# A change to a kernel

A Trainium2 kernel in Tile for eight cores. Each change is traced through the code before it is run; then its result is given, and at the end why.

## The inputs

From the reference program:

~~~python
D_MODEL = 2048
BATCH = 1
SEQ = 1024
DEPTH = 1
ATT_HEADS = 8
ATT_QK_DIM = 64
ATT_V_DIM = 2 * ATT_QK_DIM
D_ATT = ATT_HEADS * ATT_V_DIM
D_ATT_QK = ATT_HEADS * 2 * ATT_QK_DIM
Q_BLOCK = 128
D_SSM = D_MODEL // 2
SSM_GROUP = 16
SSM_GROUPS = D_SSM // SSM_GROUP
SSM_STATE = 64
DT_MIN = 1e-3
DT_MAX = 1e-1
IN_SIZES = (D_ATT_QK, D_ATT_QK, D_ATT, D_ATT, D_SSM, D_SSM, D_MODEL, D_MODEL)
N_IN = sum(IN_SIZES)
RMS_EPS = 1e-6
kernel_name = "hybrid_diffattn_s5_gated_block"
~~~

The reference program's inputs, by name, type and shape, before any split over the cores:

~~~text
x: bfloat16 [1, 1024, 2048]
ln_gain: bfloat16 [1, 2048]
w_in: bfloat16 [1, 2048, 10240]
q_norm_gain: bfloat16 [1, 64]
k_norm_gain: bfloat16 [1, 64]
lambda_q1: bfloat16 [1, 64]
lambda_k1: bfloat16 [1, 64]
lambda_q2: bfloat16 [1, 64]
lambda_k2: bfloat16 [1, 64]
subln_gain: bfloat16 [1, 128]
ssm_lambda_re: bfloat16 [1, 64, 64]
ssm_lambda_im: bfloat16 [1, 64, 64]
ssm_log_dt: bfloat16 [1, 64]
ssm_b_re: bfloat16 [1, 64, 64, 16]
ssm_b_im: bfloat16 [1, 64, 64, 16]
ssm_c_re: bfloat16 [1, 64, 16, 64]
ssm_c_im: bfloat16 [1, 64, 16, 64]
ssm_d: bfloat16 [1, 1024]
w_glu: bfloat16 [1, 1024, 1024]
b_glu: bfloat16 [1, 1024]
w_proj_att: bfloat16 [1, 1024, 2048]
w_proj_ssm: bfloat16 [1, 1024, 2048]
w_out: bfloat16 [1, 2048, 2048]
~~~

## The kernel

This version passes the check below.

~~~python
import math
import concourse.bass as bass
import concourse.tile as tile
from concourse import mybir
from concourse.libnrt import PhysicalAddress, get_dma_mask_from_physical
from concourse.libnrt_rust import logical_to_physical_core_id
from concourse.masks import make_identity
F32 = mybir.dt.float32
BF = mybir.dt.bfloat16
H16 = mybir.dt.float16
AF = mybir.ActivationFunctionType
OP = mybir.AluOpType
AX = mybir.AxisListType
P = 128
GROUPS = [list(range(8))]
EPS = 1e-6
GLU_AT = 8
def input_shard_spec():
    E = ("core_a", "core_b", "hbm")
    return {
        "x": (None, E, None),
        "ssm_lambda_re": (None, E, None),
        "ssm_lambda_im": (None, E, None),
        "ssm_log_dt": (None, E),
        "ssm_b_re": (None, E, None, None),
        "ssm_b_im": (None, E, None, None),
        "ssm_c_re": (None, E, None, None),
        "ssm_c_im": (None, E, None, None),
        "ssm_d": (None, E),
        "w_glu": (None, None, E),
        "b_glu": (None, E),
        "w_proj_att": (None, None, E),
        "w_proj_ssm": (None, None, E),
    }
def kernel(tc, ins, outs):
    nc = tc.nc
    V, S, G, T, SY = nc.vector, nc.scalar, nc.gpsimd, nc.tensor, nc.sync
    x, w_in, w_out = ins["x"], ins["w_in"], ins["w_out"]
    out = outs[0]
    from contextlib import ExitStack
    es = ExitStack()
    with es:
        per = es.enter_context(tc.sbuf_pool(name="per", bufs=1))
        rot = es.enter_context(tc.sbuf_pool(name="rot", bufs=2))
        dram = es.enter_context(tc.tile_pool(name="dram", bufs=1, space=bass.MemoryType.DRAM))
        psum = es.enter_context(tc.psum_pool(name="psum", bufs=2))
        def mm_ps(shape, dt=F32):
            return psum.tile(shape, dt, name="mm", tag="mm")
        def tr_ps(shape, dt, i):
            return psum.tile(shape, dt, name="tr%d" % i, tag="tr%d" % i, bufs=1)
        def s_ps(shape, dt, i):
            return psum.tile(shape, dt, name="s%d" % i, tag="s%d" % i, bufs=1)
        wp = es.enter_context(tc.sbuf_pool(name="wp", bufs=1, side="right"))
        wuz = wp.tile([P, 2, 16, 128], BF, name="wuz", tag="wuz")
        wu, wz = wuz[:, 0], wuz[:, 1]
        wga = wp.tile([P, 16, 256], BF, name="wga", tag="wga")
        wq = wp.tile([P, 16, 512], BF, name="wq", tag="wq")
        wgs = wp.tile([P, 16, 256], BF, name="wgs", tag="wgs")
        xTs = [wp.tile([P, 8, 4, P], H16, name="xT%d" % i, tag="xT%d" % i) for i in range(4)]
        def xm(kt, h):
            return xTs[kt // 4][:, h * 4:(h + 1) * 4, kt % 4, :]
        def xb(kt, b):
            return xTs[kt // 4][:, b, kt % 4, :]
        def load_w(dst, base, width, col=0):
            src = w_in[0, :, bass.ds(pid * width + base, width)].rearrange("(k p) c -> p k c", p=P)
            return SY.dma_start(out=dst[:, :, col:col + width], in_=src)
        def load_wu(half):
            src = w_in[0, half * 1024:(half + 1) * 1024, bass.ds(pid * 128 + 4096, 128)]
            return SY.dma_start(out=wu[:, half * 8:half * 8 + 8, :], in_=src.rearrange("(k p) c -> p k c", p=P))
        def load_wga(q):
            src = w_in[0, q * 512:(q + 1) * 512, bass.ds(pid * 256 + 6144, 256)]
            return SY.dma_start(out=wga[:, q * 4:q * 4 + 4, :], in_=src.rearrange("(k p) c -> p k c", p=P))
        tmp_es = ExitStack()
        sp = tmp_es.enter_context(tc.sbuf_pool(name="sp", bufs=1))
        sp2 = sp
        own = per.tile([P, 4, 2048], BF, name="own", tag="g1")
        xo, sqj = own[:, 0, :], own[:, 3, :]
        ho = own[:, 1, :].bitcast(H16)
        hT = own[:, 2, :].bitcast(H16).rearrange("p (k t) -> p k t", t=P)
        man_es = ExitStack()
        man_es.enter_context(tc.manual_schedule(engines={
            mybir.EngineType.PE, mybir.EngineType.Pool, mybir.EngineType.Activation,
            mybir.EngineType.DVE, mybir.EngineType.SP}))
        for q in range(4):
            SY.dma_start(out=xo[:, q * 512:(q + 1) * 512], in_=x[0, :, q * 512:(q + 1) * 512])
        gain_b = sp.tile([16, P], BF, name="gain_b")
        SY.dma_start(out=gain_b[:], in_=ins["ln_gain"][0].rearrange("(k p) -> k p", p=P))
        pid = SY.partition_id()
        par = sp.tile([P, 2, 4], BF, name="par")
        ldt = sp.tile([P, 4], BF, name="ldt")
        ident = per.tile([P, P], F32, name="ident")
        id_h = per.tile([P, P], H16, name="id_h")
        id_b = per.tile([P, P], BF, name="id_b")
        mhalf = per.tile([P, 4], F32, name="mhalf")
        io9 = sp.tile([P, 9], F32, name="io9")
        io24 = sp.tile([P, 24], F32, name="io24")
        CP = sp.tile([P, 2, 4, 2, 144], BF, name="CP")
        WP = sp.tile([P, 2, 4, 2, 128], BF, name="WP")
        TP = sp.tile([P, 8, 128], BF, name="TP")
        mask = per.tile([P, P], BF, name="mask")
        bri = sp.tile([P, 2, 4, 16], BF, name="bri")
        cnat = sp.tile([P, 2, 2, 64], BF, name="cnat")
        dsk = sp.tile([16, 8, 16], BF, name="dsk")
        lam4 = sp.tile([P, 4, 64], BF, name="lam4")
        qkg_b = per.tile([P, 4], BF, name="qkg_b")
        wglu = per.tile([P, 8, 128], BF, name="wglu")
        load_wu(0)
        load_wga(0)
        def load_att_small():
          for i, n in enumerate(("q_norm_gain", "k_norm_gain")):
            for c in range(2):
                SY.dma_start(out=qkg_b[c * 64:(c + 1) * 64, i:i + 1], in_=ins[n][0].unsqueeze(1))
          SY.dma_start(out=qkg_b[:, 2:3], in_=ins["subln_gain"][0].unsqueeze(1))
          SY.dma_start(out=qkg_b[:, 3:4], in_=ins["b_glu"][0].unsqueeze(1))
          for i, n in enumerate(("lambda_q1", "lambda_k1", "lambda_q2", "lambda_k2")):
            SY.dma_start(out=lam4[:, i, :], in_=ins[n][0].partition_broadcast(P))
        V.memset(mhalf[:], -0.5)
        make_identity(nc, ident[:])
        G.tensor_copy(id_b[:], ident[:])
        G.tensor_copy(id_h[:], ident[:])
        G.iota(io9[:], [[1, 9]], base=0, channel_multiplier=0, allow_small_or_imprecise_dtypes=True)
        G.iota(io24[:, 0:16], [[8, 16]], base=0, channel_multiplier=0, allow_small_or_imprecise_dtypes=True)
        G.iota(io24[:, 16:24], [[1, 8]], base=1, channel_multiplier=0, allow_small_or_imprecise_dtypes=True)
        for i, n in enumerate(("ssm_lambda_re", "ssm_lambda_im")):
            G.dma_start(out=par[:, i, :], in_=ins[n][0].rearrange("(j g) p -> (g p) j", g=2))
        for g2 in range(2):
            G.dma_start(
                out=ldt[g2 * 64:(g2 + 1) * 64, :],
                in_=ins["ssm_log_dt"][0].rearrange("(j g) -> g j", g=2)[g2].partition_broadcast(64),
            )
        gain = per.tile([P, 16], F32, name="gain")
        ss4 = per.tile([P, 4], F32, name="ss4")
        rs1 = per.tile([P, 1], F32, name="rs1")
        u_bf = sp.tile([P, 8, 128], BF, name="u_bf", tag="uy")
        S.activation(rs1[:], mhalf[:, 0:1], AF.Sqrt, scale=-1.0)
        def qs(q):
            return slice(q * 512, (q + 1) * 512)
        for q in range(4):
            if q % 2:
                S.activation(sqj[:, qs(q)], xo[:, qs(q)], AF.Square, accum_out=ss4[:, q:q + 1])
            else:
                V.scalar_tensor_tensor(sqj[:, qs(q)], xo[:, qs(q)], 1.0, xo[:, qs(q)], OP.mult, OP.mult,
                                       accum_out=ss4[:, q:q + 1])
        gps = tr_ps([P, 16], BF, 0)
        T.transpose(gps[:], gain_b[:], id_b[0:16, 0:16])
        V.tensor_reduce(rs1[:], ss4[:], AX.X, OP.add)
        V.tensor_scalar(rs1[:], rs1[:], 1.0 / 2048, EPS, OP.mult, OP.add)
        V.reciprocal(rs1[:], rs1[:])
        S.activation(rs1[:], rs1[:], AF.Sqrt)
        V.tensor_copy(gain[:], gps[:])
        for q in range(4):
            if q % 2:
                S.activation(ho[:, qs(q)], xo[:, qs(q)], AF.Copy, scale=rs1[:, 0:1])
            else:
                V.tensor_scalar(ho[:, qs(q)], xo[:, qs(q)], rs1[:, 0:1], None, OP.mult)
        pcs = [(0, 1), (1, 2), (2, 4), (4, 8), (8, 12), (12, 16)]
        hps = [mm_ps([P, 1, P], H16), mm_ps([P, 1, P], H16), tr_ps([P, 2, P], H16, 1), tr_ps([P, 4, P], H16, 0),
               s_ps([P, 4, P], H16, 0), s_ps([P, 4, P], H16, 1)]
        with tc.collective(replica_groups=GROUPS, shared_outs=[t[:] for t in xTs], sems=6, stream="x") as cc:
            incs, trigs, evs = [], [], []
            def dst(q):
                k0, k1 = pcs[q]
                return xTs[k0 // 4][:, :, k0 % 4:k0 % 4 + k1 - k0, :].rearrange("p r k t -> p r (k t)")
            for q, (k0, k1) in enumerate(pcs):
                for kt in range(k0, k1):
                    T.transpose(hps[q][:, kt - k0, :], ho[:, kt * P:(kt + 1) * P], id_h[:])
                for kt in range(k0, k1):
                    if q % 2:
                        ev = S.activation(hT[:, kt, :], hps[q][:, kt - k0, :], AF.Copy, scale=gain[:, kt:kt + 1])
                    else:
                        ev = V.tensor_scalar(hT[:, kt, :], hps[q][:, kt - k0, :], gain[:, kt:kt + 1], None, OP.mult)
                evs.append(ev)
                incs.append(cc.remote_dma_broadcast_einops(
                    dst(q), hT[:, k0:k1, :].rearrange("p k t -> p (k t)"),
                    remote_sem=cc.sems[q], repeat="R p f -> S p R f"))
                trigs.append(cc.last_trigger)
            for q in range(6):
                cc.wait_inc(cc.sems[q], incs[q], acquire=[dst(q)])
        def after(ins, trigger):
            tc.add_manual_dep(
                ins.ins, trigger.ins.name,
                mybir.DependencyInfo(mybir.DependencyClass.Sync, mybir.DependencyReason.DATA),
                reason="bulk load behind the gather")
            return ins
        after(load_wu(1), evs[0])
        load_wga(1)
        for q in (2, 3):
            after(load_wga(q), trigs[4])
        for i, n in enumerate(("ssm_b_re", "ssm_b_im")):
            SY.dma_start(out=bri[:, i], in_=ins[n][0].rearrange("(j g) p c -> (g p) j c", g=2))
        for i, n in enumerate(("ssm_c_re", "ssm_c_im")):
            SY.dma_start(out=cnat[:, i], in_=ins[n][0].rearrange("g c p -> (g c) p").unsqueeze(1).to_broadcast([P, 2, 64]))
        SY.dma_start(out=dsk[:], in_=ins["ssm_d"][0].rearrange("(g c) -> g c", g=8).partition_broadcast(16))
        load_w(wz, 5120, 128)
        load_w(wq, 0, 128)
        G.memset(CP[:], 0.0)
        G.memset(WP[:], 0.0)
        G.memset(TP[:], 0.0)
        G.memset(mask[:], 0.0)
        G.affine_select(mask[:], mask[:], [[-1, P]], OP.is_ge, -1.0e30, base=0, channel_multiplier=1)
        def small(w=1, dt=F32, name="sm"):
            return rot.tile([P, w], dt, name=name, tag=name, bufs=8)
        TAGS = {"w_m": "TB", "ca_m": "TC", "rm": "TA", "rm2": "TB",
                "bt": "TC", "zz": "TA", "ysb": "TA", "gs2": "TB", "rm3": "TC", "rm4": "TB",
                "kern": "uy", "CA": "cx", "X": "cx", "rt": "dec", "dec": "dec"}
        def st(shape, dt=F32, name=None):
            if name in TAGS:
                return sp2.tile(shape, dt, name=name, tag=TAGS[name])
            return sp2.tile(shape, dt, name=name)
        MAGIC = 12582912.0
        C1, C2 = 6.28125, 0.0019350051879882812
        C3 = 2 * math.pi - C1 - C2
        def reduce_angle(t, shape, name):
            k = st(shape, name=name + "_k")
            V.tensor_scalar(k[:], t[:], 1.0 / (2 * math.pi), MAGIC, OP.mult, OP.add)
            V.tensor_scalar(k[:], k[:], -MAGIC, None, OP.add)
            for c in (C1, C2, C3):
                V.scalar_tensor_tensor(t[:], k[:], -c, t[:], OP.mult, OP.add)
            V.tensor_scalar(t[:], t[:], math.pi, -math.pi, OP.min, OP.max)
        lr, li = st([P, 4], name="lr"), st([P, 4], name="li")
        V.tensor_copy(lr[:], par[:, 0])
        V.tensor_copy(li[:], par[:, 1])
        dt_ = st([P, 4], name="dt_")
        S.activation(dt_[:], ldt[:], AF.Exp)
        a = st([P, 4], name="a")
        V.tensor_tensor(a[:], lr[:], dt_[:], OP.mult)
        th = st([P, 4], name="th")
        V.tensor_tensor(th[:], li[:], dt_[:], OP.mult)
        al = st([P, 4, 9], name="al")
        io9b = io9[:].unsqueeze(1).to_broadcast([P, 4, 9])
        V.tensor_tensor(al[:], io9b, a[:].unsqueeze(2).to_broadcast([P, 4, 9]), OP.mult)
        acl = st([P, 4], name="acl")
        V.tensor_scalar(acl[:], a[:], 1.0, -1.0, OP.min, OP.max)
        E9 = st([P, 4, 9], name="E9")
        S.activation(E9[:], al[:], AF.Exp)
        tnh = st([P, 4], name="tnh")
        S.activation(tnh[:], acl[:], AF.Tanh, scale=0.5)
        reduce_angle(th, [P, 4], "th")
        ang = st([P, 2, 4, 9], name="ang")
        V.tensor_tensor(ang[:, 0], io9b, th[:].unsqueeze(2).to_broadcast([P, 4, 9]), OP.mult)
        V.tensor_scalar(ang[:, 1], ang[:, 0], math.pi / 2, None, OP.add)
        reduce_angle(ang, [P, 2, 4, 9], "ang")
        sc9 = st([P, 2, 4, 9], name="sc9")
        shf = st([P, 4], name="shf")
        phi = ang[:, 0, :, 8]
        angc = st([P, 2, 4, 24], name="angc")
        V.tensor_tensor(angc[:, 0], io24[:].unsqueeze(1).to_broadcast([P, 4, 24]),
                        phi.unsqueeze(2).to_broadcast([P, 4, 24]), OP.mult)
        V.tensor_scalar(angc[:, 1], angc[:, 0], math.pi / 2, None, OP.add)
        reduce_angle(angc, [P, 2, 4, 24], "angc")
        scc = st([P, 2, 4, 24], name="scc")
        CT = st([P, 2, 4, 16], name="CT")
        S.activation(scc[:], angc[:], AF.Sin)
        S.activation(sc9[:], ang[:], AF.Sin)
        S.activation(shf[:], th[:], AF.Sin, scale=0.5)
        ups = [mm_ps([P, 512]), mm_ps([P, 512])]
        gas = [s_ps([P, 2, 512], F32, i) for i in range(2)]
        thg = [per.tile([P, 2, 1024], H16, name="thg%d" % gi, tag="tg%d" % gi) for gi in range(2)]
        def acc(ps, w, mcol, h, q, kts=None):
            for kt in kts or range(q * 4, q * 4 + 4):
                T.matmul(ps, w[:, kt, mcol * P:(mcol + 1) * P], xm(kt, h), start=(kt == 0), stop=(kt == 15))
        def acc_u(q, kts=None):
            for h in range(2):
                acc(ups[h][:], wu, 0, h, q, kts)
        def acc_ga(q, kts=None):
            for m_ in range(2):
                for h in range(2):
                    acc(gas[m_][:, h, :], wga, m_, h, q, kts)
        for k0, k1 in pcs[:3]:
            acc_u(0, range(k0, k1))
            acc_ga(0, range(k0, k1))
        acc_u(1)
        acc_u(2)
        acc_ga(1)
        acc_u(3)
        for h in range(2):
            S.activation(u_bf[:, :, h * 64:(h + 1) * 64], ups[h][:].rearrange("p (n t) -> p t n", t=8), AF.Copy)
        ud = dram.tile([8, P, 128], BF, name="ud")
        SY.dma_start(out=ud[:].rearrange("t q n -> q t n"), in_=u_bf[:])
        load_w(wq, 1024, 128, col=128)
        U = sp.tile([P, 8, 128], BF, name="U")
        for t in range(8):
            l = 7 - t
            SY.dma_start(out=U[l * 16:(l + 1) * 16], in_=ud[t].rearrange("(g c) n -> c g n", c=16))
        load_w(wq, 2048, 128, col=256)
        load_w(wq, 3072, 128, col=384)
        load_att_small()
        load_w(wgs, 8192, 256)
        SY.dma_start(out=wglu[:], in_=ins["w_glu"][0].rearrange("(r p) c -> p r c", p=P))
        rotc = st([P, 2, 4, 128], name="rotc")
        rsh = [P, 4, 16, 8]
        def hi(i):
            return scc[:, i, :, 0:16].unsqueeze(3).to_broadcast(rsh)
        def lo(i):
            return scc[:, i, :, 16:24].unsqueeze(2).to_broadcast(rsh)
        rv = rotc[:].rearrange("p r j (a b) -> p r j a b", b=8)
        rt = st([P, 4, 128], name="rt")
        rt4 = rt[:].rearrange("p j (a b) -> p j a b", b=8)
        G.tensor_tensor(rv[:, 0], hi(0), lo(1), OP.mult)
        G.tensor_tensor(rt4, hi(1), lo(0), OP.mult)
        G.tensor_tensor(rotc[:, 0], rotc[:, 0], rt[:], OP.add)
        G.tensor_tensor(rv[:, 1], hi(1), lo(1), OP.mult)
        G.tensor_tensor(rt4, hi(0), lo(0), OP.mult)
        G.tensor_tensor(rotc[:, 1], rotc[:, 1], rt[:], OP.subtract)
        A9 = st([P, 2, 4, 9], name="A9")
        V.tensor_tensor(A9[:, 0], E9[:], sc9[:, 1], OP.mult)
        V.tensor_tensor(A9[:, 1], E9[:], sc9[:, 0], OP.mult)
        em1 = st([P, 4], name="em1")
        V.tensor_scalar(em1[:], E9[:, :, 1], -1.0, None, OP.add)
        om = st([P, 4], name="om")
        V.tensor_scalar(om[:], tnh[:], -1.0, 1.0, OP.mult, OP.add)
        V.reciprocal(om[:], om[:])
        V.scalar_tensor_tensor(om[:], tnh[:], 2.0, om[:], OP.mult, OP.mult)
        inr = st([P, 4], name="inr")
        V.tensor_tensor(inr[:], acl[:], a[:], OP.is_equal)
        V.tensor_tensor(om[:], om[:], em1[:], OP.subtract)
        V.tensor_tensor(om[:], om[:], inr[:], OP.mult)
        V.tensor_tensor(em1[:], em1[:], om[:], OP.add)
        nr = st([P, 4], name="nr")
        V.tensor_tensor(nr[:], em1[:], sc9[:, 1, :, 1], OP.mult)
        V.tensor_tensor(shf[:], shf[:], shf[:], OP.mult)
        V.scalar_tensor_tensor(nr[:], shf[:], -2.0, nr[:], OP.mult, OP.add)
        ni = A9[:, 1, :, 1]
        den, t4 = st([P, 4], name="den"), st([P, 4], name="t4")
        V.tensor_tensor(den[:], lr[:], lr[:], OP.mult)
        V.tensor_tensor(t4[:], li[:], li[:], OP.mult)
        V.tensor_tensor(den[:], den[:], t4[:], OP.add)
        V.reciprocal(den[:], den[:])
        co = st([P, 2, 4], name="co")
        V.tensor_tensor(co[:, 0], nr[:], lr[:], OP.mult)
        V.tensor_tensor(t4[:], ni, li[:], OP.mult)
        V.tensor_tensor(co[:, 0], co[:, 0], t4[:], OP.add)
        V.tensor_tensor(co[:, 1], ni, lr[:], OP.mult)
        V.tensor_tensor(t4[:], nr[:], li[:], OP.mult)
        V.tensor_tensor(co[:, 1], co[:, 1], t4[:], OP.subtract)
        V.tensor_tensor(co[:, 0], co[:, 0], den[:], OP.mult)
        V.tensor_tensor(co[:, 1], co[:, 1], den[:], OP.mult)
        def cmul(dst, ar, ai, br, bi, shape, nm, neg_im=False, dst2=None):
            m = st([P, 2] + shape, name=nm + "_m")
            V.tensor_tensor(m[:, 0], ar, br, OP.mult)
            V.tensor_tensor(m[:, 1], ai, bi, OP.mult)
            V.tensor_tensor(dst[:, 0], m[:, 0], m[:, 1], OP.subtract)
            V.tensor_tensor(m[:, 0], ar, bi, OP.mult)
            V.tensor_tensor(m[:, 1], ai, br, OP.mult)
            if neg_im:
                V.scalar_tensor_tensor(dst[:, 1], m[:, 0], -1.0, m[:, 1], OP.mult, OP.subtract)
            else:
                V.tensor_tensor(dst[:, 1], m[:, 0], m[:, 1], OP.add)
        def bc_c(ap, n):
            return ap.unsqueeze(2).to_broadcast([P, 4, n])
        Bb = st([P, 2, 4, 16], name="Bb")
        cmul(Bb, bc_c(co[:, 0], 16), bc_c(co[:, 1], 16), bri[:, 0], bri[:, 1], [4, 16], "bb")
        Bbf = st([P, 2, 4, 16], BF, name="Bbf")
        V.tensor_copy(Bbf[:], Bb[:])
        W = st([P, 2, 4, 8, 16], BF, name="W")
        sh8 = [P, 4, 8, 16]
        cmul(W,
             A9[:, 0, :, 0:8].unsqueeze(3).to_broadcast(sh8), A9[:, 1, :, 0:8].unsqueeze(3).to_broadcast(sh8),
             Bb[:, 0].unsqueeze(2).to_broadcast(sh8), Bb[:, 1].unsqueeze(2).to_broadcast(sh8),
             [4, 8, 16], "w")
        def ga_rest(m_):
            for q in range(2, 4):
                for h in range(2):
                    acc(gas[m_][:, h, :], wga, m_, h, q)
            S.activation(thg[0][:, m_, :], gas[m_][:].rearrange("p h t -> p (h t)"), AF.Tanh, scale=0.5)
        ga_rest(0)
        cps = [tr_ps([P, P], BF, i) for i in range(2)]
        for i in range(2):
            T.transpose(cps[i][:], cnat[:, i].rearrange("q d p -> q (d p)"), id_b[:])
        for i in range(2):
            pv = cps[i][:].rearrange("q (j g c) -> q g j c", g=2, c=16)
            for g2 in range(2):
                V.tensor_copy(CT[g2 * 64:(g2 + 1) * 64, i], pv[g2 * 64:(g2 + 1) * 64, g2])
        CA = st([P, 2, 4, 9, 16], BF, name="CA")
        sh9 = [P, 4, 9, 16]
        cmul(CA,
             A9[:, 0].unsqueeze(3).to_broadcast(sh9), A9[:, 1].unsqueeze(3).to_broadcast(sh9),
             CT[:, 0].unsqueeze(2).to_broadcast(sh9), CT[:, 1].unsqueeze(2).to_broadcast(sh9),
             [4, 9, 16], "ca", neg_im=True)
        for g2 in range(2):
            sl = slice(g2 * 64, (g2 + 1) * 64)
            for ri in range(2):
                V.tensor_copy(CP[sl, ri, :, g2, :], CA[sl, ri].rearrange("q j l c -> q j (l c)"))
        y2 = per.tile([P, 8, 128], BF, name="y2")
        y2s = sp.tile([P, 1024], BF, name="y2s", tag="uy")
        yd = dram.tile([8, P, 128], BF, name="yd")
        ssd = {}
        def ssm_b():
            bre = s_ps([P, 2, 4, 128], F32, 1)
            for ri in range(2):
                for j in range(4):
                    for g2 in range(2):
                        T.matmul(bre[:, ri, j, :], WP[:, ri, j, g2, :], U[:, 2 * j + g2, :],
                                 start=(g2 == 0), stop=(g2 == 1))
            sn, cs = rotc[:, 0], rotc[:, 1]
            m = st([P, 2, 4, 128], name="rm")
            bt = st([P, 2, 4, 128], name="bt")
            V.tensor_tensor(m[:, 0], bre[:, 0], cs, OP.mult)
            V.tensor_tensor(m[:, 1], bre[:, 1], sn, OP.mult)
            V.tensor_tensor(bt[:, 0], m[:, 0], m[:, 1], OP.add)
            m2 = st([P, 2, 4, 128], name="rm2")
            V.tensor_tensor(m2[:, 0], bre[:, 1], cs, OP.mult)
            V.tensor_tensor(m2[:, 1], bre[:, 0], sn, OP.mult)
            V.tensor_tensor(bt[:, 1], m2[:, 0], m2[:, 1], OP.subtract)
            dec = st([P, 4, 128], name="dec")
            V.tensor_copy(dec[:], E9[:, :, 8].unsqueeze(2).to_broadcast([P, 4, 128]))
            V.memset(dec[:, :, 0:1], 0.0)
            z = st([P, 2, 4, 128], name="zz")
            for ri in range(2):
                V.tensor_tensor_scan(z[:, ri].rearrange("p j n -> p (j n)"), dec[:].rearrange("p j n -> p (j n)"),
                                     bt[:, ri].rearrange("p j n -> p (j n)"), 0.0, OP.mult, OP.add)
            m3 = st([P, 2, 4, 128], name="rm3")
            m4 = st([P, 2, 4, 128], name="rm4")
            X = st([P, 2, 4, 128], BF, name="X")
            V.memset(X[:, :, :, 0:1], 0.0)
            V.tensor_tensor(m3[:, 0], z[:, 0], cs, OP.mult)
            V.tensor_tensor(m3[:, 1], z[:, 1], sn, OP.mult)
            V.tensor_tensor(X[:, 0, :, 1:128], m3[:, 0, :, 0:127], m3[:, 1, :, 0:127], OP.subtract)
            G.tensor_tensor(m4[:, 0], z[:, 0], sn, OP.mult)
            G.tensor_tensor(m4[:, 1], z[:, 1], cs, OP.mult)
            G.tensor_tensor(X[:, 1, :, 1:128], m4[:, 0, :, 0:127], m4[:, 1, :, 0:127], OP.add)
            ssd["X"] = X
        def ssm_y():
            X = ssd["X"]
            yps = s_ps([P, 8, 128], F32, 0)
            for j in range(4):
                for g2 in range(2):
                    g = 2 * j + g2
                    T.matmul(yps[:, g, :], TP[:, g, :], U[:, g, :], start=True, stop=False)
                    T.matmul(yps[:, g, :], CP[:, 0, j, g2, 16:144], X[:, 0, j, :], start=False, stop=False)
                    T.matmul(yps[:, g, :], CP[:, 1, j, g2, 16:144], X[:, 1, j, :], start=False, stop=True)
            ysb = st([P, 1024], name="ysb")
            S.copy(ysb[:], yps[:].rearrange("p g n -> p (g n)"))
            yf = ysb[:]
            s2 = st([P, 1024], name="gs2")
            for hh in range(2):
                cs_ = slice(hh * 512, (hh + 1) * 512)
                S.activation(s2[:, cs_], yf[:, cs_], AF.Square)
                V.tensor_scalar(s2[:, cs_], s2[:, cs_], 0.044715, 1.0, OP.mult, OP.add)
                V.tensor_tensor(s2[:, cs_], s2[:, cs_], yf[:, cs_], OP.mult)
                S.activation(s2[:, cs_], s2[:, cs_], AF.Tanh, scale=math.sqrt(2.0 / math.pi))
                V.scalar_tensor_tensor(y2s[:, cs_], s2[:, cs_], 1.0, yf[:, cs_], OP.add, OP.mult)
            for t in range(8):
                SY.dma_start(out=yd[t].rearrange("(g c) n -> c g n", c=16),
                             in_=y2s[t * 16:(t + 1) * 16, :].rearrange("c (g n) -> c g n", g=8))
            SY.dma_start(out=y2[:], in_=yd[:].rearrange("t q n -> q t n"))
        zps = []
        def do_z(h):
            ps = tr_ps([P, 512], F32, 1 - h)
            for q in range(4):
                acc(ps[:], wz, 0, h, q)
            zps.append(ps)
        ga_rest(1)
        ps = tr_ps([P, 8, P], BF, 0)
        for ri in range(2):
            for j in range(4):
                T.transpose(ps[:, ri * 4 + j, :], W[:, ri, j].rearrange("q l c -> q (l c)"), id_b[:])
        for g2 in range(2):
            V.tensor_copy(
                WP[:].rearrange("q r j g p -> q (r j) g p")[:, :, g2, g2 * 64:(g2 + 1) * 64],
                ps[:, :, g2 * 64:(g2 + 1) * 64])
        kps = s_ps([16, 8, 128], F32, 0)
        for j in range(4):
            for g2 in range(2):
                g = 2 * j + g2
                T.matmul(kps[:, g, :], Bbf[:, 0, j, :], CP[:, 0, j, g2, 0:128], start=True, stop=False)
                T.matmul(kps[:, g, :], Bbf[:, 1, j, :], CP[:, 1, j, g2, 0:128], start=False, stop=True)
        dd = st([16, 8, 16], name="dd")
        V.tensor_tensor(dd[:], dsk[:], ident[0:16, 0:16].unsqueeze(1).to_broadcast([16, 8, 16]), OP.mult)
        kern = st([16, 8, 128], BF, name="kern")
        V.tensor_copy(kern[:, :, 16:128], kps[:, :, 16:128])
        V.tensor_tensor(kern[:, :, 0:16], kps[:, :, 0:16], dd[:], OP.add)
        for l in range(8):
            ti = 7 - l
            SY.dma_start(
                out=TP[l * 16:(l + 1) * 16, :, ti * 16:128], in_=kern[:, :, 0:(8 - ti) * 16])
        do_z(0)
        ssm_b()
        do_z(1)
        szs = per.tile([P, 1024], BF, name="szs")
        for h in range(2):
            tz = rot.tile([P, 512], F32, name="tz2", tag="tzs")
            S.activation(tz[:], zps[h][:], AF.Tanh, scale=0.5)
            V.scalar_tensor_tensor(szs[:, h * 512:(h + 1) * 512], tz[:], 1.0, zps[h][:], OP.add, OP.mult)
        lpr = sp.tile([P, 2, 64], F32, name="lpr")
        V.tensor_tensor(lpr[:], lam4[:, 0:4:2, :], lam4[:, 1:4:2, :], OP.mult)
        lsum = sp.tile([P, 2], F32, name="lsum")
        V.tensor_reduce(lsum[:], lpr[:], AX.X, OP.add)
        lex = sp.tile([P, 2], F32, name="lex")
        S.activation(lex[:], lsum[:], AF.Exp)
        nlam = per.tile([P, 1], F32, name="nlam")
        V.scalar_tensor_tensor(nlam[:], lex[:, 1:2], -0.2, lex[:, 0:1], OP.add, OP.subtract)
        qkg = per.tile([P, 4], F32, name="qkg")
        V.tensor_scalar(qkg[:, 0:1], qkg_b[:, 0:1], 0.125, None, OP.mult)
        V.tensor_copy(qkg[:, 1:2], qkg_b[:, 1:2])
        V.tensor_scalar(qkg[:, 2:3], qkg_b[:, 2:3], 0.4, None, OP.mult)
        V.tensor_scalar(qkg[:, 3:4], qkg_b[:, 3:4], 0.5, None, OP.mult)
        man_es.close()
        pe_es = ExitStack()
        pe_es.enter_context(tc.manual_schedule(engines={mybir.EngineType.PE, mybir.EngineType.Pool}))
        qT = per.tile([P, 1024], H16, name="qT")
        kT = per.tile([P, 1024], H16, name="kT")
        vsb = per.tile([P, 8, P], BF, name="vsb")
        sza = per.tile([P, 8, P], BF, name="sza")
        yattT = per.tile([P, 1024], BF, name="yattT")
        qps, qks = {}, {}
        def q_mm(b, half):
            if half == 0:
                qps[b] = mm_ps([P, 512])
            ps = qps[b]
            for kt in range(half * 8, half * 8 + 8):
                T.matmul(ps[:], xb(kt, b), wq[:, kt, :], start=(kt == 0), stop=(kt == 15))
        qrs = {}
        def q_ev1(b):
            ps = qps[b]
            sq = rot.tile([P, 256], F32, name="sq", tag="sq")
            S.activation(sq[:], ps[:, 0:256], AF.Square)
            ss = small(4, name="qss")
            V.tensor_reduce(ss[:], sq[:].rearrange("p (a d) -> p a d", d=64), AX.X, OP.add)
            ms = small(4, name="qms")
            V.tensor_scalar(ms[:], ss[:], 1.0 / 64, EPS, OP.mult, OP.add)
            qrs[b] = rs = small(4, name="qrs")
            G.tensor_tensor(rs[:], ms[:], mhalf[:, 0:4], OP.pow)
        def q_ev2(b):
            ps = qps[b]
            S.copy(vsb[:, b, :], ps[:, 256:384])
            tz = rot.tile([P, P], F32, name="tz", tag="tz")
            S.activation(tz[:], ps[:, 384:512], AF.Tanh, scale=0.5)
            qk = qks[b] = rot.tile([P, 256], H16, name="qk", tag="qk")
            V.tensor_tensor(qk[:].rearrange("p (a d) -> p a d", d=64),
                            ps[:, 0:256].rearrange("p (a d) -> p a d", d=64),
                            qrs[b][:].unsqueeze(2).to_broadcast([P, 4, 64]), OP.mult)
            V.scalar_tensor_tensor(sza[:, b, :], tz[:], 1.0, ps[:, 384:512], OP.add, OP.mult)
        def k_tr(b):
            tp = tr_ps([P, 2, P], H16, 0)
            qk = qks[b]
            T.transpose(tp[:, 0, :], qk[:, 0:128], id_h[:])
            T.transpose(tp[:, 1, :], qk[:, 128:256], id_h[:])
            S.activation(qT[:, b * P:(b + 1) * P], tp[:, 0, :], AF.Copy, scale=qkg[:, 0:1])
            if b == 0:
                S.activation(kT[:, 0:P], tp[:, 1, :], AF.Copy, scale=qkg[:, 1:2])
                return
            V.tensor_scalar(kT[:, b * P:(b + 1) * P], tp[:, 1, :], qkg[:, 1:2], None, OP.mult)
        att = {}
        def a_qk(i):
            nk = (i + 1) * P
            dc = i * P // 512
            spss = []
            for c in range(2):
                sps = s_ps([P, 1024], F32, c)
                T.matmul(sps[:, i * P:(i + 1) * P], id_b[:], mask[:], start=True, stop=False, skip_group_check=True)
                spss.append(sps)
            for n0 in range(0, nk, 512):
                n1 = min(n0 + 512, nk)
                for c in range(2):
                    sl = slice(c * 64, (c + 1) * 64)
                    T.matmul(spss[c][:, n0:n1], qT[sl, i * P:(i + 1) * P], kT[sl, n0:n1],
                             start=(n0 // 512 != dc), stop=True, skip_group_check=True)
            nms = []
            for c in range(2):
                nm = small(1, name="nm")
                V.tensor_reduce(nm[:], spss[c][:, 0:nk], AX.X, OP.max, negate=True)
                nms.append(nm)
            att[i] = (spss, nms)
        def a_exp(i):
            nk = (i + 1) * P
            spss, nms = att[i]
            pr, ls = [], []
            for c in range(2):
                p_ = rot.tile([P, 1024], BF, name="p%d" % c, tag="p%d" % c)
                l_ = small(1, name="l%d" % c)
                S.activation(p_[:, 0:nk], spss[c][:, 0:nk], AF.Exp, bias=nms[c][:, 0:1], accum_out=l_[:])
                pr.append(p_)
                ls.append(l_)
            att[i] = (pr, ls)
        def a_cc(i):
            pr, ls = att[i]
            r1 = small(1, name="r1")
            V.reciprocal(r1[:], ls[1][:])
            cc = small(1, name="cc")
            V.scalar_tensor_tensor(cc[:], r1[:], nlam[:, 0:1], ls[0][:], OP.mult, OP.mult)
            e2 = small(1, name="e2")
            V.scalar_tensor_tensor(e2[:], ls[0][:], EPS, ls[0][:], OP.mult, OP.mult)
            att[i] = (pr, cc, e2)
        def a_wd(i):
            nk = (i + 1) * P
            pr, cc, e2 = att[i]
            wd = pr[0]
            V.scalar_tensor_tensor(wd[:, 0:nk], pr[1][:, 0:nk], cc[:, 0:1], pr[0][:, 0:nk], OP.mult, OP.add)
            att[i] = (wd, e2)
        def b_tr(i):
            wd, e2 = att[i]
            wt_ps = tr_ps([P, 8, P], BF, 0)
            for kb in range(i + 1):
                T.transpose(wt_ps[:, kb, :], wd[:, kb * P:(kb + 1) * P], id_b[:])
            wT = rot.tile([P, 8, P], BF, name="wT", tag="wT")
            S.copy(wT[:, 0:i + 1, :], wt_ps[:, 0:i + 1, :])
            att[i] = (wT, e2)
        def c_pv(i):
            wT, e2 = att[i]
            o = tr_ps([P, P], F32, 1)
            for kb in range(i + 1):
                T.matmul(o[:], wT[:, kb, :], vsb[:, kb, :], start=(kb == 0), stop=(kb == i))
            sq = rot.tile([P, P], F32, name="osq", tag="osq")
            ss = small(1, name="oss")
            S.activation(sq[:], o[:], AF.Square, accum_out=ss[:])
            att[i] = (o, ss, e2)
        def c_ms(i):
            o, ss, e2 = att[i]
            ms = small(1, name="oms")
            V.scalar_tensor_tensor(ms[:], ss[:], 1.0 / 128, e2[:], OP.mult, OP.add)
            rs = small(1, name="ors")
            G.tensor_tensor(rs[:], ms[:], mhalf[:, 0:1], OP.pow)
            att[i] = (o, rs)
        def c_ya(i):
            o, rs = att[i]
            y = rot.tile([P, P], BF, name="ya", tag="ya")
            V.scalar_tensor_tensor(y[:], o[:], rs[:, 0:1], sza[:, i, :], OP.mult, OP.mult)
            att[i] = y
        def d_tr(i):
            yt = tr_ps([P, P], BF, 1)
            T.transpose(yt[:], att[i][:], id_b[:])
            V.tensor_scalar(yattT[:, i * P:(i + 1) * P], yt[:], qkg[:, 2:3], None, OP.mult)
        def gather(dst, src, stream, pat="R p f -> S p R f", rearr=None):
            with tc.collective(replica_groups=GROUPS, shared_outs=[dst], sems=1, stream=stream) as cc:
                (recv,) = cc.sems
                kw = {"repeat": pat} if rearr is None else {"rearrange": rearr}
                inc = cc.remote_dma_broadcast_einops(dst, src, remote_sem=recv, **kw)
                cc.wait_inc(recv, inc, acquire=[dst])
                return cc.last_trigger
        def do_glu():
            y2f = y2[:].rearrange("q t n -> q (t n)")
            for h in range(2):
                ps = mm_ps([P, 512])
                for r in range(8):
                    T.matmul(ps[:], wglu[:, r, :], yg[:, r, h * 512:(h + 1) * 512], start=(r == 0), stop=(r == 7))
                tg = rot.tile([P, 512], F32, name="tg", tag="tzs")
                S.activation(tg[:], ps[:], AF.Tanh, bias=qkg[:, 3:4], scale=0.25)
                V.scalar_tensor_tensor(tg[:], tg[:], 1.0, y2f[:, h * 512:(h + 1) * 512], OP.add, OP.mult)
                V.tensor_tensor(
                    yss[:].rearrange("p (n t) -> p t n", t=8)[:, h * 4:(h + 1) * 4, :],
                    tg[:].rearrange("p (t n) -> p t n", t=4),
                    szs[:].rearrange("p (n t) -> p t n", t=8)[:, h * 4:(h + 1) * 4, :], OP.mult)
            yssg = per.tile([P, 8, 1024], BF, name="yssg", tag="g0")
            return yssg
        gps_ = {}
        def gate(m_, h, part):
            if part == 0:
                gps_[0] = mm_ps([P, 512])
            ps = gps_[0]
            for q in (part * 2, part * 2 + 1):
                acc(ps[:], wgs, m_, h, q)
            if part == 1:
                S.activation(thg[1][:, m_, h * 512:(h + 1) * 512], ps[:], AF.Tanh, scale=0.5)
        wo = {}
        wov = w_out[0].rearrange("(r m p) c -> m p r c", m=2, p=P)
        def load_wo(pool, i, n, tag):
            t = pool.tile([P, n, 2, 2048], BF, name="wo%d" % i, tag=tag)
            loads = []
            for k in range(n):
                m_, rh = (i + k) // 4, (i + k) % 4
                loads.append(SY.dma_start(out=t[:, k], in_=wov[m_, :, rh * 2:(rh + 1) * 2, :]))
                for r in range(2):
                    wo[(m_, rh * 2 + r)] = t[:, k, r, :]
            return loads
        fill = [(m_, h) for m_ in range(2) for h in range(2)]
        def dense(k, part):
            if k < 8:
                q_mm(k, part)
            else:
                gate(*fill[k - 8], part)
        yg = per.tile([P, 8, 1024], BF, name="yg", tag="g0")
        loop_es = ExitStack()
        for k in range(12):
            if k == 2:
                loop_es.enter_context(tc.manual_schedule(engines={
                    mybir.EngineType.PE, mybir.EngineType.Pool, mybir.EngineType.DVE, mybir.EngineType.Activation}))
            iq, ia, ib, ic, idd = k, k - 2, k - 3, k - 3, k - 4
            dense(k, 0)
            if k == 1:
                ssm_y()
            if 0 <= ia < 8:
                a_qk(ia)
            if 0 <= ib < 7:
                b_tr(ib)
            if 0 <= idd < 6:
                d_tr(idd)
            if 0 <= ia < 8:
                a_exp(ia)
            if k == 11:
                c_pv(7)
                c_ms(7)
                c_ya(7)
            if k == GLU_AT + 1:
                gather(yssg[:], yss[:], "ssm")
            dense(k, 1)
            if idd == 6:
                d_tr(6)
            if iq < 8:
                q_ev1(iq)
            if 0 <= ia < 8:
                a_cc(ia)
            if 0 <= ic < 7:
                c_pv(ic)
            if 0 <= k - 1 < 8:
                k_tr(k - 1)
            if 0 <= ic < 7:
                c_ms(ic)
            if 0 <= ia < 8:
                a_wd(ia)
            if iq < 8:
                q_ev2(iq)
            if 0 <= ic < 7:
                c_ya(ic)
            if k == 10:
                b_tr(7)
            if k == 0:
                load_wo(wp, 0, 1, "wuz")
                load_wo(wp, 1, 1, "wga")
            if k == 5:
                trig = gather(yg[:], y2[:].rearrange("q t n -> q (t n)"), "ssm")
                tmp_es.close()
                late = es.enter_context(tc.sbuf_pool(name="late", bufs=1, reuse_waits="tile"))
                wpa = late.tile([P, 8, 256], BF, name="wpa")
                after(SY.dma_start(out=wpa[:], in_=ins["w_proj_att"][0].rearrange("(r p) c -> p r c", p=P)), trig)
                wps = late.tile([P, 8, 256], BF, name="wps")
                after(SY.dma_start(out=wps[:], in_=ins["w_proj_ssm"][0].rearrange("(r p) c -> p r c", p=P)), trig)
                yss = late.tile([P, 1024], BF, name="yss")
                for ld in load_wo(late, 4, 2, "wo45"):
                    after(ld, trig)
                xres = late.tile([P, 2048], BF, name="xres")
                after(SY.dma_start(out=xres[:], in_=x[0]), trig)
            if k == GLU_AT:
                load_wo(wp, 2, 2, "wq")
                yssg = do_glu()
        load_wo(wp, 6, 1, "xT0")
        m2a = late.tile([P, 2, 2, 512], F32, name="m2a")
        def p_ssm(m_, h):
            hs = slice(h * 512, (h + 1) * 512)
            pb = mm_ps([P, 512])
            for r in range(8):
                T.matmul(pb[:], wps[:, r, m_ * P:(m_ + 1) * P], yssg[:, r, hs], start=(r == 0), stop=(r == 7))
            V.scalar_tensor_tensor(m2a[:, m_, h, :], thg[1][:, m_, hs], 1.0, pb[:], OP.add, OP.mult)
        d_tr(7)
        yattg = per.tile([P, 8, 1024], BF, name="yattg", tag="g1")
        trig = gather(yattg[:], yattT[:], "att")
        for ld in load_wo(wp, 7, 1, "xT1"):
            after(ld, trig)
        ogs = [wp.tile([P, 8, 512], BF, name="og%d" % i, tag=t) for i, t in enumerate(("xT2", "xT3", "wgs"))]
        for og in ogs:
            G.memset(og[:].bitcast(F32), 0.0)
        p_ssm(0, 0)
        p_ssm(0, 1)
        p_ssm(1, 0)
        p_ssm(1, 1)
        mgs = []
        for m_ in range(2):
            mrg = late.tile([P, 1024], BF, name="mrg%d" % m_)
            for h in range(2):
                hs = slice(h * 512, (h + 1) * 512)
                for cs in ([hs] if not (m_ == 1 and h == 1) else [slice(512, 768), slice(768, 1024)]):
                    n_ = cs.stop - cs.start
                    pa = mm_ps([P, n_])
                    for r in range(8):
                        T.matmul(pa[:], wpa[:, r, m_ * P:(m_ + 1) * P], yattg[:, r, cs], start=(r == 0), stop=(r == 7))
                    m1 = rot.tile([P, n_], F32, name="m1", tag="tzs")
                    V.scalar_tensor_tensor(m1[:], thg[0][:, m_, cs], 1.0, pa[:], OP.add, OP.mult)
                    V.scalar_tensor_tensor(mrg[:, cs], m2a[:, m_, h, cs.start - h * 512:cs.stop - h * 512], 0.125,
                                           m1[:], OP.mult, OP.add)
            mg = late.tile([P, 8, P], BF, name="mg%d" % m_)
            gather(mg[:], mrg[:].rearrange("p (s t) -> p s t", s=8), "mrg", rearr="R p S t -> S p R t")
            mgs.append(mg)
        ogs.append(per.tile([P, 8, 512], BF, name="og3", tag="g0"))
        G.memset(ogs[3][:].bitcast(F32), 0.0)
        cols = [(0, 256), (256, 512), (512, 768), (768, 1024), (1024, 1280), (1280, 1536), (1536, 1792), (1792, 2048)]
        NC = len(cols)
        def halves(og):
            return [og[:].rearrange("p r (i c) -> p i r c", i=2)[:, i] for i in range(2)]
        ogv = halves(ogs[0]) + halves(ogs[1]) + halves(ogs[2]) + halves(ogs[3])
        ops_ = {}
        def o_mm(ms, n):
            c0, c1 = cols[n]
            if ms == 0:
                ops_[n] = (mm_ps([P, c1 - c0]) if n // 2 == 2 else
                           (s_ps, tr_ps, None, s_ps)[n // 2]([P, c1 - c0], F32, n % 2))[:]
            for r in range(8):
                T.matmul(ops_[n], mgs[ms][:, r, :], wo[(ms, r)][:, c0:c1],
                         start=(ms == 0 and r == 0), stop=(ms == 1 and r == 7))
        def o_ev(n):
            c0, c1 = cols[n]
            V.scalar_tensor_tensor(ogv[n][:, 0, :], ops_[n], 0.5, xres[:, c0:c1], OP.mult, OP.add)
        for n in range(4):
            o_mm(0, n)
        for n in range(4):
            o_mm(1, n)
            o_ev(n)
        for n in range(4, NC):
            o_mm(0, n)
            o_mm(1, n)
            o_ev(n)
        loop_es.close()
        pe_es.close()
        with tc.collective(replica_groups=GROUPS, shared_outs=[og[:, 1:8, :] for og in ogv], sems=NC, stream="out") as cc:
            for arm in tc.SwitchCoreId([mybir.EngineType.Pool]):
                rank = arm.logical % 8
                node = arm.node_id_4
                phys = [logical_to_physical_core_id(arm.logical - rank + q, node, trn_type="TRN2") for q in range(8)]
                masks = [get_dma_mask_from_physical(p, phys[0]) for p in phys]
                dst = PhysicalAddress.from_phys(phys[0], node_id=node)
                if rank:
                    for n in range(NC):
                        cc.remote_dma(ogv[n][:, rank, :], ogv[n][:, 0, :], remote_sem=cc.sems[n], pid=dst.pnc,
                                      routing_id=arm.pa.rid, dma_engine_mask=masks[rank])
                else:
                    cc.wait_entry_barrier(synchronizes=[])
                    for n in range(NC):
                        cc.wait_inc(cc.sems[n], sum(bin(m).count("1") for m in masks[1:]),
                                    acquire=[ogv[n][:, 1:8, :]])
        with tc.If(pid == 0):
            for n in range(NC):
                SY.dma_start(out=out[0].rearrange("(r p) c -> p r c", p=P)[:, :, cols[n][0]:cols[n][1]],
                             in_=ogv[n])
~~~

## The check

Each version is built for the chip and then run in the instruction-level simulator with its race detector on. The run must end, and the outputs must be finite and agree with the reference within bounds. A version can fail by a data race, a semaphore race, a deadlock, NaN or inf, wrong values, a read of memory that it has not written, or a refusal by the build. The simulator fills memory that was never written with NaN and refuses most reads of bytes that still belong to an earlier tile. Tile gives a tile its slot at its first write; tiles of one tag take their slots in the order in which the code first writes them, while other ready work may be reordered; a deadlock over slots is found when the kernel is built.

## Change 1, to the kernel above

~~~diff
--- before.py
+++ after.py
@@ -94,8 +94,7 @@
         mhalf = per.tile([P, 4], F32, name="mhalf")
         io9 = sp.tile([P, 9], F32, name="io9")
         io24 = sp.tile([P, 24], F32, name="io24")
-        CP = sp.tile([P, 2, 4, 2, 144], BF, name="CP")
-        WP = sp.tile([P, 2, 4, 2, 128], BF, name="WP")
+        WT = sp.tile([P, 8, 128], BF, name="WT")
         TP = sp.tile([P, 8, 128], BF, name="TP")
         mask = per.tile([P, P], BF, name="mask")
         bri = sp.tile([P, 2, 4, 16], BF, name="bri")
@@ -115,6 +114,8 @@
           for i, n in enumerate(("lambda_q1", "lambda_k1", "lambda_q2", "lambda_k2")):
             SY.dma_start(out=lam4[:, i, :], in_=ins[n][0].partition_broadcast(P))
         V.memset(mhalf[:], -0.5)
+        warm = sp.tile([P, 512], BF, name="warm")
+        V.memset(warm[:], 0.0)
         make_identity(nc, ident[:])
         G.tensor_copy(id_b[:], ident[:])
         G.tensor_copy(id_h[:], ident[:])
@@ -141,8 +142,14 @@
             else:
                 V.scalar_tensor_tensor(sqj[:, qs(q)], xo[:, qs(q)], 1.0, xo[:, qs(q)], OP.mult, OP.mult,
                                        accum_out=ss4[:, q:q + 1])
+        wps_ = mm_ps([P, 512])
+        def warm_up(n):
+            for _ in range(n):
+                T.matmul(wps_[:], warm[:, 0:P], warm[:], start=True, stop=True)
+        warm_up(7)
         gps = tr_ps([P, 16], BF, 0)
         T.transpose(gps[:], gain_b[:], id_b[0:16, 0:16])
+        warm_up(7)
         V.tensor_reduce(rs1[:], ss4[:], AX.X, OP.add)
         V.tensor_scalar(rs1[:], rs1[:], 1.0 / 2048, EPS, OP.mult, OP.add)
         V.reciprocal(rs1[:], rs1[:])
@@ -193,8 +200,6 @@
         SY.dma_start(out=dsk[:], in_=ins["ssm_d"][0].rearrange("(g c) -> g c", g=8).partition_broadcast(16))
         load_w(wz, 5120, 128)
         load_w(wq, 0, 128)
-        G.memset(CP[:], 0.0)
-        G.memset(WP[:], 0.0)
         G.memset(TP[:], 0.0)
         G.memset(mask[:], 0.0)
         G.affine_select(mask[:], mask[:], [[-1, P]], OP.is_ge, -1.0e30, base=0, channel_multiplier=1)
@@ -202,7 +207,7 @@
             return rot.tile([P, w], dt, name=name, tag=name, bufs=8)
         TAGS = {"w_m": "TB", "ca_m": "TC", "rm": "TA", "rm2": "TB",
                 "bt": "TC", "zz": "TA", "ysb": "TA", "gs2": "TB", "rm3": "TC", "rm4": "TB",
-                "kern": "uy", "CA": "cx", "X": "cx", "rt": "dec", "dec": "dec"}
+                "kern": "uy", "CA": "ca", "X": "cx", "rt": "dec", "dec": "dec"}
         def st(shape, dt=F32, name=None):
             if name in TAGS:
                 return sp2.tile(shape, dt, name=name, tag=TAGS[name])
@@ -270,8 +275,8 @@
             acc_u(0, range(k0, k1))
             acc_ga(0, range(k0, k1))
         acc_u(1)
+        acc_ga(1)
         acc_u(2)
-        acc_ga(1)
         acc_u(3)
         for h in range(2):
             S.activation(u_bf[:, :, h * 64:(h + 1) * 64], ups[h][:].rearrange("p (n t) -> p t n", t=8), AF.Copy)
@@ -377,10 +382,7 @@
              A9[:, 0].unsqueeze(3).to_broadcast(sh9), A9[:, 1].unsqueeze(3).to_broadcast(sh9),
              CT[:, 0].unsqueeze(2).to_broadcast(sh9), CT[:, 1].unsqueeze(2).to_broadcast(sh9),
              [4, 9, 16], "ca", neg_im=True)
-        for g2 in range(2):
-            sl = slice(g2 * 64, (g2 + 1) * 64)
-            for ri in range(2):
-                V.tensor_copy(CP[sl, ri, :, g2, :], CA[sl, ri].rearrange("q j l c -> q j (l c)"))
+        SL = [slice(g2 * 64, (g2 + 1) * 64) for g2 in range(2)]
         y2 = per.tile([P, 8, 128], BF, name="y2")
         y2s = sp.tile([P, 1024], BF, name="y2s", tag="uy")
         yd = dram.tile([8, P, 128], BF, name="yd")
@@ -390,8 +392,8 @@
             for ri in range(2):
                 for j in range(4):
                     for g2 in range(2):
-                        T.matmul(bre[:, ri, j, :], WP[:, ri, j, g2, :], U[:, 2 * j + g2, :],
-                                 start=(g2 == 0), stop=(g2 == 1))
+                        T.matmul(bre[SL[g2], ri, j, :], WT[:, ri * 4 + j, SL[g2]], U[:, 2 * j + g2, :],
+                                 start=True, stop=True)
             sn, cs = rotc[:, 0], rotc[:, 1]
             m = st([P, 2, 4, 128], name="rm")
             bt = st([P, 2, 4, 128], name="bt")
@@ -425,12 +427,15 @@
             yps = s_ps([P, 8, 128], F32, 0)
             for j in range(4):
                 for g2 in range(2):
-                    g = 2 * j + g2
-                    T.matmul(yps[:, g, :], TP[:, g, :], U[:, g, :], start=True, stop=False)
-                    T.matmul(yps[:, g, :], CP[:, 0, j, g2, 16:144], X[:, 0, j, :], start=False, stop=False)
-                    T.matmul(yps[:, g, :], CP[:, 1, j, g2, 16:144], X[:, 1, j, :], start=False, stop=True)
+                    T.matmul(yps[:, g2 * 4 + j, :], TP[:, g2 * 4 + j, :], U[:, 2 * j + g2, :], start=True, stop=False,
+                             skip_group_check=True)
+                for ri in range(2):
+                    for g2 in range(2):
+                        T.matmul(yps[:, g2 * 4 + j, :], CA[SL[g2], ri, j, 1:9, :].rearrange("p l c -> p (l c)"),
+                                 X[SL[g2], ri, j, :], start=False, stop=(ri == 1), skip_group_check=True)
             ysb = st([P, 1024], name="ysb")
-            S.copy(ysb[:], yps[:].rearrange("p g n -> p (g n)"))
+            for g2 in range(2):
+                S.copy(ysb[:].rearrange("p (j g n) -> p g j n", g=2, j=4)[:, g2], yps[:, g2 * 4:g2 * 4 + 4, :])
             yf = ysb[:]
             s2 = st([P, 1024], name="gs2")
             for hh in range(2):
@@ -455,18 +460,17 @@
         for ri in range(2):
             for j in range(4):
                 T.transpose(ps[:, ri * 4 + j, :], W[:, ri, j].rearrange("q l c -> q (l c)"), id_b[:])
-        for g2 in range(2):
-            V.tensor_copy(
-                WP[:].rearrange("q r j g p -> q (r j) g p")[:, :, g2, g2 * 64:(g2 + 1) * 64],
-                ps[:, :, g2 * 64:(g2 + 1) * 64])
+        V.tensor_copy(WT[:], ps[:])
         kps = s_ps([16, 8, 128], F32, 0)
         for j in range(4):
-            for g2 in range(2):
-                g = 2 * j + g2
-                T.matmul(kps[:, g, :], Bbf[:, 0, j, :], CP[:, 0, j, g2, 0:128], start=True, stop=False)
-                T.matmul(kps[:, g, :], Bbf[:, 1, j, :], CP[:, 1, j, g2, 0:128], start=False, stop=True)
+            for ri in range(2):
+                for g2 in range(2):
+                    T.matmul(kps[:, g2 * 4 + j, :], Bbf[SL[g2], ri, j, :],
+                             CA[SL[g2], ri, j, 0:8, :].rearrange("p l c -> p (l c)"),
+                             start=(ri == 0), stop=(ri == 1), skip_group_check=True)
         dd = st([16, 8, 16], name="dd")
-        V.tensor_tensor(dd[:], dsk[:], ident[0:16, 0:16].unsqueeze(1).to_broadcast([16, 8, 16]), OP.mult)
+        V.tensor_tensor(dd[:].rearrange("p (g j) c -> p g j c", g=2), dsk[:].rearrange("p (j g) c -> p g j c", g=2),
+                        ident[0:16, 0:16].unsqueeze(1).unsqueeze(1).to_broadcast([16, 2, 4, 16]), OP.mult)
         kern = st([16, 8, 128], BF, name="kern")
         V.tensor_copy(kern[:, :, 16:128], kps[:, :, 16:128])
         V.tensor_tensor(kern[:, :, 0:16], kps[:, :, 0:16], dd[:], OP.add)
~~~

### Trace

1. The hunks in order.
- `CP` [P,2,4,2,144] and `WP` [P,2,4,2,128] go from pool `sp`; `WT` [P,8,128] BF comes.
- `warm` [P,512] BF in `sp`, zeroed on DVE.
- `wps_` (tag "mm", one bank) takes 14 matmuls around the `gps` transpose.
- The memsets of `CP` and `WP` on Pool go.
- `CA` moves from tag "cx" to a new tag "ca"; `X` keeps "cx".
- `acc_ga(1)` moves before `acc_u(2)`.
- The copies CA to CP go; `SL` holds the two partition halves.
- `bre` takes one M=64 matmul per (ri, j, g2).
- `yps` slots become g2*4+j, with K=64 matmuls on `CA` and `X`; `ysb` is filled by two permuting copies.
- `WT` is copied whole from `ps`; `kps` uses K=64 and slots g2*4+j; `dd` is permuted.

2. Space. Removed per partition: CP 2·4·2·144·2 = 4608 B and WP 4096 B. Added: WT 2048, warm 1024, and "ca" 2304 while "cx" falls from 2304 to 2048. The net is −8704 + 2048 + 1024 + 2048 = −3584 B. `sp` shrinks, and `late` keeps its sizes. In PSUM the tags are unchanged: mm 2 banks, tr0 and tr1 one each, s0 and s1 two each, which is 8.

3. Warm-up. `V.memset(warm[:], 0.0)` writes all 512 columns before `T.matmul(wps_[:], warm[:, 0:P], warm[:], ...)`, and both accesses are tracked. N=512 fp32 fills one bank exactly, and every matmul has start and stop, so no group stays open. Does the extra "mm" tile block a slot? `wps_` takes the first slot, `hps[0]` the second, and `hps[1]` needs the first again. All accessors of `wps_` are PE matmuls that precede the `hps[1]` transposes in PE order, so its release needs nothing later. `ups[0]` then waits for the eviction of `hps[0]` and `ups[1]` for that of `hps[1]`; those are DVE and ACT instructions ahead of anything that needs `ups`. No cycle. `wps_` is never read, so its values do not matter. The name does not clash with the later `wps`, which is a different identifier.

4. Order of `acc_ga(1)`. It reads `wga` rows 4 to 7 (`load_wga(1)`) and xT1, pieces q=3. `load_wga(1)` follows `after(load_wu(1), evs[0])` on SP, and evs[0] is the first transposed piece's eviction, which depends on PE work before any projection. `acc_u(1)` ahead of it already needs the same xT1 piece. Accumulation starts at kt=0 only, and `ups` and `gas` lie in separate banks. Moving the block cannot make a cycle.

5. Lifetime of `CA`. It is now read in `ssm_y` at k=1, after `X` has been written in `ssm_b`. Were both in "cx", `X` would wait for a read of `CA` that itself follows `X`. The line `"CA": "ca", "X": "cx"` separates them, and no other entry or default name is "ca" (`ca_m` maps to "TC"). `tmp_es.close()` comes at k=5, past the last read. All of `CA`, 2·4·9·16, is written by `cmul` before use: dst[:,0] and dst[:,1] over [4,9,16].

6. `WT` and `bre`. `ps` is [P,8,128] BF, 2048 B, one bank; the eight transposes fill all of it. `V.tensor_copy(WT[:], ps[:])` has one PSUM input and an SBUF output, legal for bf16 reads. Old WP for g2 held zeros except columns g2·64 to g2·64+63, which equalled `ps` there. So old bre rows 0–63 came from U[:, 2j] and rows 64–127 from U[:, 2j+1]. New: lhsT `WT[:, ri*4+j, SL[g2]]` is K=128, M=64, output partitions 64·g2. For ri=1, j=3, g2=1: WT slot 7, columns 64–127, U slot 7, rows 64–127. The same values result. Does a start clear a neighbour's sum? By the Trainium skill's PSUM page a first matmul clears only bits, over the bank and the quadrants written, and each group here is a single matmul, so nothing later accumulates. The two halves use different column tiles of one bank, at disjoint partitions, which that page allows. Every row of `bre` is written before DVE reads it.

7. `kps`. Slots 0–3 (g2=0) lie in bank 0, slots 4–7 in bank 1, 512 B per slot. Trip j=0: ri=0 g2=0 starts bank 0, ri=0 g2=1 starts bank 1, ri=1 g2=0 adds to slot 0, ri=1 g2=1 adds to slot 4. Then j=1 starts slot 1: its clear hits the bits of the finished slot 0, harmless. The last trip j=3 ends slots 3 and 7. Within a bank no two groups are open at once. Row tiles: K rows 0–63 write only bank 0 and rows 64–127 only bank 1, so the forbidden case of different row tiles in one bank is avoided; that is what the slot order g2*4+j provides. Operands: `Bbf[SL[g2], ri, j, :]` is [64,16], and CA l=0..7 flattens to 128 contiguous elements. The old CP columns 0:128 were those same l, zero in the other half, so dropping 64 rows changes nothing.

8. `dd`, `kern`, `TP`. `dd` viewed "(g j)" receives `dsk` viewed "(j g)": dd slot g·4+j holds the skip of group 2j+g. For slot 5, g=1, j=1, group 3; kps slot 5 is also g2=1, j=1, built from Bbf[64:128, :, 1], which is group 3. They agree. The identity goes [16,16] to [16,1,1,16], broadcast to [16,2,4,16]: three free dims, as `rsh` has. `kern` keeps that order into `TP`, whose untouched part is still zeroed by the kept `G.memset(TP[:], 0.0)`.

9. `yps`. For j: TP slot j with U[:, 2j] starts bank 0; TP slot 4+j with U[:, 2j+1] starts bank 1; then ri=0 and ri=1 add the halves. The question is whether the start at j=1 hurts j=0: j=0 has had its three matmuls already in PE program order, and the TensorE page says matmuls complete in order. No harm. CA l=1..8 equals the old columns 16:144; X rows match by `SL[g2]`. Full-K TP writes share a bank with a 64-row tile, but a K=128 matmul occupies all row groups, so it is not a second row tile beside the first.

10. `ysb`. "p (j g n) -> p g j n" with g=2, j=4 gives n=128; for g2=1 the columns are (2j+1)·128, from yps slots 4..7. Both copies together write all 1024 columns, before the Square reads. Each reads one bank, tracked against the PE writes there. `yps` is released after both, before `a_qk` takes "s0".

11. Removed blocks. Pool's memsets and DVE's CP copies had no hand-written waits, and no printed line still names `CP` or `WP`. For DVE operand quadrants, the permuted `dd` inputs both start at partition 0.

12. Weighing. No fault was found. The riskiest new access is the pair of K=64 row tiles on `kps` and `yps`; the slot index `g2 * 4 + j` closes it by giving each row tile its own bank, with matching permutations in `dd`, `TP` and `ysb`. The residue is an unseen builder rule on the M=64 output or on unread PSUM. The forecast is that the version passes.

Verdict before the run: it passes the check (chance of passing: 88 in 100).

### Result

The version passed the check.

## Why change 1 passed

A near version deadlocked:

~~~text
concourse.bass_interp.DeadlockException: Deadlock detected!
Tile wo6_1531 (needed by I-1532, InstDMACopy from kernel.py::665) is waiting for a slot of tag 'xT0' of pool 'wp' (bufs=1); all of that tag's slots are held by xT0_112.
Tile wo2_1356 (needed by I-1357, InstDMACopy from kernel.py::665) is waiting for a slot of tag 'wq' of pool 'wp' (bufs=1); all of that tag's slots are held by wq_110.
Tile X_622 (needed by I-623, InstMemset from kernel.py::417) is waiting for a slot of tag 'cx' of pool 'sp' (bufs=1); all of that tag's slots are held by CA_503.
If the tiles on a line above must be live at the same time, raise bufs= for their tag or give some of them another tag.
[cut]
~~~

From that version to this one:

~~~diff
--- before.py
+++ after.py
@@ -208,5 +208,5 @@
         TAGS = {"w_m": "TB", "ca_m": "TC", "rm": "TA", "rm2": "TB",
                 "bt": "TC", "zz": "TA", "ysb": "TA", "gs2": "TB", "rm3": "TC", "rm4": "TB",
-                "kern": "uy", "CA": "cx", "X": "cx", "rt": "dec", "dec": "dec"}
+                "kern": "uy", "CA": "ca", "X": "cx", "rt": "dec", "dec": "dec"}
         def st(shape, dt=F32, name=None):
             if name in TAGS:
@@ -428,6 +428,6 @@
             for j in range(4):
                 for g2 in range(2):
-                    T.matmul(yps[:, g2 * 4 + j, :], TP[:, g2 * 4 + j, :], U[:, 2 * j + g2, :], start=True, stop=False)
-            for j in range(4):
+                    T.matmul(yps[:, g2 * 4 + j, :], TP[:, g2 * 4 + j, :], U[:, 2 * j + g2, :], start=True, stop=False,
+                             skip_group_check=True)
                 for ri in range(2):
                     for g2 in range(2):
@@ -435,5 +435,6 @@
                                  X[SL[g2], ri, j, :], start=False, stop=(ri == 1), skip_group_check=True)
             ysb = st([P, 1024], name="ysb")
-            S.copy(ysb[:], yps[:].rearrange("p g n -> p (g n)"))
+            for g2 in range(2):
+                S.copy(ysb[:].rearrange("p (j g n) -> p g j n", g=2, j=4)[:, g2], yps[:, g2 * 4:g2 * 4 + 4, :])
             yf = ysb[:]
             s2 = st([P, 1024], name="gs2")
@@ -446,6 +447,6 @@
                 V.scalar_tensor_tensor(y2s[:, cs_], s2[:, cs_], 1.0, yf[:, cs_], OP.add, OP.mult)
             for t in range(8):
-                SY.dma_start(out=yd[t].rearrange("(j g c) n -> c g j n", g=2, c=16),
-                             in_=y2s[t * 16:(t + 1) * 16, :].rearrange("c (g j n) -> c g j n", g=2, j=4))
+                SY.dma_start(out=yd[t].rearrange("(g c) n -> c g n", c=16),
+                             in_=y2s[t * 16:(t + 1) * 16, :].rearrange("c (g n) -> c g n", g=8))
             SY.dma_start(out=y2[:], in_=yd[:].rearrange("t q n -> q t n"))
         zps = []
~~~

The easiest place to break was the life of `CA`. In the earlier passing kernel, `CA` and `X` could share tag "cx": the last reads of `CA` were the `V.tensor_copy(CP[sl, ri, :, g2, :], ...)` lines, before `ssm_b` first writes `X`. The change drops `CP`, so one matmul in `ssm_y` takes both tiles as operands: `CA[SL[g2], ri, j, 1:9, :]` and `X[SL[g2], ri, j, :]`. Both must be live at once.

`"CA": "ca", "X": "cx"` gives each its own slot. The near version kept `"CA": "cx"`. Its message says `X_622`, needed by the memset `I-623`, waits for a slot of 'cx', all held by `CA_503`. That is `V.memset(X[:, :, :, 0:1], 0.0)`, the first write of `X`. `CA` is released only after its matmuls in `ssm_y`, and those need `X` written, so the wait closes on itself. The 'xT0' and 'wq' lines are likely loads stuck behind it.

The deciding rule comes from the code and the message: a tile in a bufs=1 tag gets its slot only when the earlier tile has no access left, read or write. A deadlock over slots is found when the kernel is built, so the near version was never simulated.

The trace in hindsight. Step 5 decided it: it named the wait of `X` for a read of `CA` that itself follows `X`, and closed it with the tag line; the near version's message shows that same wait. The sums of steps 2, 7 and 8 recount correctly: a net of −3584 B, eight PSUM banks, group 3 in slot 5. The residue in step 12, "an unseen builder rule on the M=64 output or on unread PSUM", was a guess; the pass settles it for this build and the simulator only. The row-tile reasoning in steps 7 and 9 is not run on a chip.

To carry over. When a change removes a copy and lets later instructions read the original tile directly, check every tile that shares its bufs=1 tag: if one instruction now needs both, they need separate tags or a larger `bufs=`.
